# SBUF placement of the packed rotary-query buffer in the MLA stage

A Trainium2 kernel in raw Bass, reviewed for correctness before it was run.

## The reference

~~~python
import math
import jax, jax.numpy as jnp
from jax import lax
import numpy as np
D_MODEL = 2048
BATCH = 1
SEQ = 256
DEPTH = 2
N_MIXERS = 2
N_RET_LAYERS = (DEPTH + 1) // 2
N_POOL_LAYERS = DEPTH // 2
EPS = 1e-6
N_RET_HEADS = 8
RET_QK_DIM = D_MODEL
RET_V_DIM = 2 * D_MODEL
RET_HEAD_QK = RET_QK_DIM // N_RET_HEADS
RET_HEAD_V = RET_V_DIM // N_RET_HEADS
RET_GATE_DIM = RET_V_DIM
RET_IN_COLS = 2 * RET_QK_DIM + RET_V_DIM + RET_GATE_DIM
RET_CHUNK = 128
ROPE_BASE = 10000.0
POOL_WIDTH = 2 * D_MODEL
POOL_WINDOWS = (2, 4, 8, 16)
POOL_GROUPS = len(POOL_WINDOWS)
POOL_GROUP_DIM = POOL_WIDTH // POOL_GROUPS
def rms_norm(x, g):
    xf = x.astype(jnp.float32)
    y = xf * lax.rsqrt(jnp.mean(xf * xf, axis=-1, keepdims=True) + EPS)
    return (y * g.astype(jnp.float32)).astype(x.dtype)
def rope(x, seq_len):
    d = x.shape[-1]
    half = d // 2
    inv = ROPE_BASE ** (-jnp.arange(half, dtype=jnp.float32) / half)
    ang = jnp.arange(seq_len, dtype=jnp.float32)[:, None] * inv[None, :]
    cos = jnp.cos(ang)[None, :, None, :]
    sin = jnp.sin(ang)[None, :, None, :]
    x1, x2 = x[..., :half], x[..., half:]
    return jnp.concatenate([x1 * cos - x2 * sin, x1 * sin + x2 * cos], axis=-1)
def retention_log_decay():
    h = jnp.arange(N_RET_HEADS, dtype=jnp.float32)
    return jnp.log1p(-jnp.exp2(-5.0 - h))
def chunkwise_retention(q, k, v):
    B, S, H, dk = q.shape
    dv = v.shape[-1]
    C = RET_CHUNK
    NC = S // C
    lg = retention_log_decay()
    idx = jnp.arange(C, dtype=jnp.float32)
    diff = idx[:, None] - idx[None, :]
    mask = jnp.where(diff[None] >= 0,
                     jnp.exp(jnp.maximum(diff, 0.0)[None] * lg[:, None, None]), 0.0)
    q_decay = jnp.exp((idx[None, :] + 1.0) * lg[:, None])
    k_decay = jnp.exp((C - 1.0 - idx[None, :]) * lg[:, None])
    chunk_decay = jnp.exp(C * lg)
    def to_chunks(t):
        return t.reshape(B, NC, C, H, t.shape[-1]).transpose(1, 0, 3, 2, 4)
    qc, kc, vc = to_chunks(q), to_chunks(k), to_chunks(v)
    def body(state, inp):
        qi, ki, vi = inp
        scores = jnp.einsum('bhid,bhjd->bhij', qi, ki) * mask[None]
        inner = jnp.einsum('bhij,bhje->bhie', scores, vi)
        cross = jnp.einsum('bhid,bhde->bhie', qi * q_decay[None, :, :, None], state)
        new_state = (chunk_decay[None, :, None, None] * state
                     + jnp.einsum('bhjd,bhje->bhde', ki * k_decay[None, :, :, None], vi))
        return new_state, inner + cross
    state0 = jnp.zeros((B, H, dk, dv), jnp.float32)
    _, out = lax.scan(body, state0, (qc, kc, vc))
    return out.transpose(1, 0, 3, 2, 4).reshape(B, S, H, dv)
def retention_layer(x, g_norm, w_in, gn, w_out):
    B, S, _ = x.shape
    h = rms_norm(x, g_norm)
    p = h @ w_in
    q, k, v, z = jnp.split(p, [RET_QK_DIM, 2 * RET_QK_DIM, 2 * RET_QK_DIM + RET_V_DIM], axis=-1)
    q = rope(q.astype(jnp.float32).reshape(B, S, N_RET_HEADS, RET_HEAD_QK), S)
    k = rope(k.astype(jnp.float32).reshape(B, S, N_RET_HEADS, RET_HEAD_QK), S) * (RET_HEAD_QK ** -0.5)
    v = v.astype(jnp.float32).reshape(B, S, N_RET_HEADS, RET_HEAD_V)
    o = chunkwise_retention(q, k, v)
    mu = jnp.mean(o, axis=-1, keepdims=True)
    var = jnp.mean(jnp.square(o - mu), axis=-1, keepdims=True)
    o = ((o - mu) * lax.rsqrt(var + EPS)).reshape(B, S, RET_V_DIM) * gn.astype(jnp.float32)
    o = o.astype(x.dtype) * jax.nn.silu(z)
    return o @ w_out
def pooling_layer(x, g_norm, w_in, w_grp, b_grp, scale, w_out):
    B, S, _ = x.shape
    h = rms_norm(x, g_norm)
    p = h @ w_in
    u, z = jnp.split(p, [POOL_WIDTH], axis=-1)
    u = u.reshape(B, S, POOL_GROUPS, POOL_GROUP_DIM)
    uf = u.astype(jnp.float32)
    cs = jnp.concatenate([jnp.zeros((B, 1, POOL_GROUPS, POOL_GROUP_DIM), jnp.float32),
                          jnp.cumsum(uf, axis=1)], axis=1)
    t = jnp.arange(S)
    pooled = []
    for gi, w in enumerate(POOL_WINDOWS):
        lo = jnp.maximum(t + 1 - w, 0)
        cnt = jnp.minimum(t + 1, w).astype(jnp.float32)[None, :, None]
        win_sum = cs[:, 1:, gi] - jnp.take(cs[:, :, gi], lo, axis=1)
        pooled.append(win_sum / cnt)
    pooled = jnp.stack(pooled, axis=2)
    mix = (pooled - uf).astype(x.dtype)
    mix = jnp.einsum('bsgc,gcd->bsgd', mix, w_grp) + b_grp
    mix = mix.reshape(B, S, POOL_WIDTH) * scale
    return (mix * jax.nn.silu(z)) @ w_out
def first_inputs(seed: int = 0) -> dict:
    key = jax.random.key(seed)
    ks = jax.random.split(key, 13)
    f32 = jnp.float32
    nr, npl = N_RET_LAYERS, N_POOL_LAYERS
    return {
        "x": jax.random.normal(ks[0], (BATCH, SEQ, D_MODEL), f32),
        "ret_norm": 1.0 + 0.05 * jax.random.normal(ks[1], (nr, D_MODEL), f32),
        "ret_w_in": jax.random.normal(ks[2], (nr, D_MODEL, RET_IN_COLS), f32) * D_MODEL ** -0.5,
        "ret_gn": 1.0 + 0.05 * jax.random.normal(ks[3], (nr, RET_V_DIM), f32),
        "ret_w_out": jax.random.normal(ks[4], (nr, RET_V_DIM, D_MODEL), f32) * RET_V_DIM ** -0.5,
        "pool_norm": 1.0 + 0.05 * jax.random.normal(ks[5], (npl, D_MODEL), f32),
        "pool_w_in": jax.random.normal(ks[6], (npl, D_MODEL, 2 * POOL_WIDTH), f32) * D_MODEL ** -0.5,
        "pool_w_grp": jax.random.normal(ks[7], (npl, POOL_GROUPS, POOL_GROUP_DIM, POOL_GROUP_DIM), f32) * POOL_GROUP_DIM ** -0.5,
        "pool_b_grp": 0.01 * jax.random.normal(ks[8], (npl, POOL_GROUPS, POOL_GROUP_DIM), f32),
        "pool_scale": 1.0 + 0.1 * jax.random.normal(ks[9], (npl, POOL_WIDTH), f32),
        "pool_w_out": jax.random.normal(ks[10], (npl, POOL_WIDTH, D_MODEL), f32) * POOL_WIDTH ** -0.5,
        "final_norm": 1.0 + 0.05 * jax.random.normal(ks[11], (D_MODEL,), f32),
    }
def first_block(x, ret_norm, ret_w_in, ret_gn, ret_w_out, pool_norm, pool_w_in,
              pool_w_grp, pool_b_grp, pool_scale, pool_w_out, final_norm):
    h = x
    for i in range(DEPTH):
        j = i // N_MIXERS
        if i % N_MIXERS == 0:
            h = h + retention_layer(h, ret_norm[j], ret_w_in[j], ret_gn[j], ret_w_out[j])
        else:
            h = h + pooling_layer(h, pool_norm[j], pool_w_in[j], pool_w_grp[j],
                                  pool_b_grp[j], pool_scale[j], pool_w_out[j])
    return rms_norm(h, final_norm)
DEPTH_2 = 1
Q_BLOCK = 128
ROPE_THETA = 10000.0
NORM_EPS = 1e-6
MLA_HEADS = 8
MLA_NOPE_DIM = 128
MLA_ROPE_DIM = 64
MLA_V_DIM = 128
MLA_Q_LORA = 512
MLA_KV_LORA = 256
MLA_OUT = MLA_HEADS * MLA_V_DIM
DIFF_HEADS = 4
DIFF_HEAD_DIM = 128
DIFF_V_DIM = 2 * DIFF_HEAD_DIM
DIFF_W = DIFF_HEADS * 2 * DIFF_HEAD_DIM
DIFF_OUT = DIFF_HEADS * DIFF_V_DIM
MIX_WIDTH = MLA_OUT + DIFF_OUT
IN_SPLITS = (MLA_Q_LORA, MLA_KV_LORA, MLA_ROPE_DIM, DIFF_W, DIFF_W, DIFF_W)
IN_WIDTH = sum(IN_SPLITS)
MEM_TOKENS = 256
X_HEADS = 4
X_HEAD_DIM = 128
X_WIDTH = X_HEADS * X_HEAD_DIM
FFN_HIDDEN = int(math.ceil(8 * D_MODEL / 3 / 256) * 256)
def rms_norm_2(x, g, eps=NORM_EPS):
    xf = x.astype(jnp.float32)
    y = xf * lax.rsqrt(jnp.mean(xf * xf, axis=-1, keepdims=True) + eps)
    return (y * g.astype(jnp.float32)).astype(x.dtype)
def rope_tables(positions, dim):
    inv_freq = ROPE_THETA ** (-jnp.arange(0, dim, 2, dtype=jnp.float32) / dim)
    ang = positions.astype(jnp.float32)[..., None] * inv_freq
    return jnp.cos(ang), jnp.sin(ang)
def apply_rope(t, cos, sin):
    shp = cos.shape[:2] + (1,) * (t.ndim - 3) + cos.shape[-1:]
    c, s = cos.reshape(shp), sin.reshape(shp)
    half = t.shape[-1] // 2
    t1 = t[..., :half].astype(jnp.float32)
    t2 = t[..., half:].astype(jnp.float32)
    return jnp.concatenate([t1 * c - t2 * s, t1 * s + t2 * c], axis=-1).astype(t.dtype)
def _to_blocks(t):
    b, s = t.shape[:2]
    return jnp.moveaxis(t.reshape((b, s // Q_BLOCK, Q_BLOCK) + t.shape[2:]), 1, 0)
def _from_blocks(t):
    t = jnp.moveaxis(t, 0, 1)
    return t.reshape((t.shape[0], t.shape[1] * t.shape[2]) + t.shape[3:])
def mla_attention(q_nope, q_rope, k_nope, k_rope, v):
    scale = (MLA_NOPE_DIM + MLA_ROPE_DIM) ** -0.5
    def block(qs):
        qn_b, qr_b = qs
        s = (jnp.einsum('bqhd,bkhd->bhqk', qn_b, k_nope)
             + jnp.einsum('bqhr,bkr->bhqk', qr_b, k_rope))
        p = jax.nn.softmax(s.astype(jnp.float32) * scale, axis=-1).astype(v.dtype)
        return jnp.einsum('bhqk,bkhd->bqhd', p, v)
    return _from_blocks(lax.map(block, (_to_blocks(q_nope), _to_blocks(q_rope))))
def diff_attention(q1, q2, k1, k2, v, lam):
    scale = DIFF_HEAD_DIM ** -0.5
    def block(qs):
        q1_b, q2_b = qs
        p1 = jax.nn.softmax(jnp.einsum('bqhd,bkhd->bhqk', q1_b, k1).astype(jnp.float32) * scale, axis=-1)
        p2 = jax.nn.softmax(jnp.einsum('bqhd,bkhd->bhqk', q2_b, k2).astype(jnp.float32) * scale, axis=-1)
        p = (p1 - lam * p2).astype(v.dtype)
        return jnp.einsum('bhqk,bkhe->bqhe', p, v)
    return _from_blocks(lax.map(block, (_to_blocks(q1), _to_blocks(q2))))
def second_inputs(seed: int = 0) -> dict:
    key = jax.random.key(seed)
    ks = iter(jax.random.split(key, 40))
    def dense(shape):
        return jax.random.normal(next(ks), shape, jnp.float32) * (shape[-2] ** -0.5)
    def gain(n):
        return 1.0 + 0.02 * jax.random.normal(next(ks), (DEPTH_2, n), jnp.float32)
    x = jax.random.normal(next(ks), (BATCH, SEQ, D_MODEL), jnp.float32)
    mem = jax.random.normal(next(ks), (BATCH, MEM_TOKENS, D_MODEL), jnp.float32)
    offsets = jax.random.randint(next(ks), (BATCH, 1), 0, 1024, dtype=jnp.int32)
    positions = jnp.arange(SEQ, dtype=jnp.int32)[None, :] + offsets
    return {
        "x": x,
        "mem": mem,
        "positions": positions,
        "g_mix": gain(D_MODEL),
        "w_in": dense((DEPTH_2, D_MODEL, IN_WIDTH)),
        "g_q_lat": gain(MLA_Q_LORA),
        "w_uq": dense((DEPTH_2, MLA_Q_LORA, MLA_HEADS * (MLA_NOPE_DIM + MLA_ROPE_DIM))),
        "g_kv_lat": gain(MLA_KV_LORA),
        "w_ukv": dense((DEPTH_2, MLA_KV_LORA, MLA_HEADS * (MLA_NOPE_DIM + MLA_V_DIM))),
        "lambda_q1": 0.1 * jax.random.normal(next(ks), (DEPTH_2, DIFF_HEAD_DIM), jnp.float32),
        "lambda_k1": 0.1 * jax.random.normal(next(ks), (DEPTH_2, DIFF_HEAD_DIM), jnp.float32),
        "lambda_q2": 0.1 * jax.random.normal(next(ks), (DEPTH_2, DIFF_HEAD_DIM), jnp.float32),
        "lambda_k2": 0.1 * jax.random.normal(next(ks), (DEPTH_2, DIFF_HEAD_DIM), jnp.float32),
        "g_diff_sub": gain(DIFF_V_DIM),
        "w_out": dense((DEPTH_2, MIX_WIDTH, D_MODEL)),
        "g_xattn": gain(D_MODEL),
        "g_mem": gain(D_MODEL),
        "w_xq": dense((DEPTH_2, D_MODEL, X_WIDTH)),
        "w_xk": dense((DEPTH_2, D_MODEL, X_WIDTH)),
        "w_xv": dense((DEPTH_2, D_MODEL, X_WIDTH)),
        "w_xo": dense((DEPTH_2, X_WIDTH, D_MODEL)),
        "g_ffn": gain(D_MODEL),
        "w_gate": dense((DEPTH_2, D_MODEL, FFN_HIDDEN)),
        "w_up": dense((DEPTH_2, D_MODEL, FFN_HIDDEN)),
        "w_down": dense((DEPTH_2, FFN_HIDDEN, D_MODEL)),
        "g_final": 1.0 + 0.02 * jax.random.normal(next(ks), (D_MODEL,), jnp.float32),
    }
def second_block(x, mem, positions, g_mix, w_in, g_q_lat, w_uq, g_kv_lat, w_ukv,
              lambda_q1, lambda_k1, lambda_q2, lambda_k2, g_diff_sub, w_out,
              g_xattn, g_mem, w_xq, w_xk, w_xv, w_xo,
              g_ffn, w_gate, w_up, w_down, g_final):
    b, s, _ = x.shape
    m_len = mem.shape[1]
    cos_r, sin_r = rope_tables(positions, MLA_ROPE_DIM)
    cos_d, sin_d = rope_tables(positions, DIFF_HEAD_DIM)
    split_pts = [int(v) for v in np.cumsum(IN_SPLITS)[:-1]]
    for layer in range(DEPTH_2):
        h = rms_norm_2(x, g_mix[layer])
        proj = h @ w_in[layer]
        c_q, c_kv, k_rope, dq, dk, dv = jnp.split(proj, split_pts, axis=-1)
        q = (rms_norm_2(c_q, g_q_lat[layer]) @ w_uq[layer]).reshape(b, s, MLA_HEADS, MLA_NOPE_DIM + MLA_ROPE_DIM)
        q_nope = q[..., :MLA_NOPE_DIM]
        q_rope = apply_rope(q[..., MLA_NOPE_DIM:], cos_r, sin_r)
        kv = (rms_norm_2(c_kv, g_kv_lat[layer]) @ w_ukv[layer]).reshape(b, s, MLA_HEADS, MLA_NOPE_DIM + MLA_V_DIM)
        k_nope, v_mla = kv[..., :MLA_NOPE_DIM], kv[..., MLA_NOPE_DIM:]
        k_rope = apply_rope(k_rope, cos_r, sin_r)
        out_mla = mla_attention(q_nope, q_rope, k_nope, k_rope, v_mla).reshape(b, s, MLA_OUT)
        dq = apply_rope(dq.reshape(b, s, DIFF_HEADS, 2, DIFF_HEAD_DIM), cos_d, sin_d)
        dk = apply_rope(dk.reshape(b, s, DIFF_HEADS, 2, DIFF_HEAD_DIM), cos_d, sin_d)
        dv = dv.reshape(b, s, DIFF_HEADS, DIFF_V_DIM)
        lambda_init = 0.8 - 0.6 * math.exp(-0.3 * layer)
        lam = (jnp.exp(jnp.sum(lambda_q1[layer].astype(jnp.float32) * lambda_k1[layer].astype(jnp.float32)))
               - jnp.exp(jnp.sum(lambda_q2[layer].astype(jnp.float32) * lambda_k2[layer].astype(jnp.float32)))
               + lambda_init)
        o_diff = diff_attention(dq[..., 0, :], dq[..., 1, :], dk[..., 0, :], dk[..., 1, :], dv, lam)
        o_diff = rms_norm_2(o_diff, g_diff_sub[layer], eps=1e-5) * (1.0 - lambda_init)
        out_diff = o_diff.reshape(b, s, DIFF_OUT)
        x = x + jnp.concatenate([out_mla, out_diff], axis=-1) @ w_out[layer]
        hx = rms_norm_2(x, g_xattn[layer])
        hm = rms_norm_2(mem, g_mem[layer])
        xq = (hx @ w_xq[layer]).reshape(b, s, X_HEADS, X_HEAD_DIM)
        xk = (hm @ w_xk[layer]).reshape(b, m_len, X_HEADS, X_HEAD_DIM)
        xv = (hm @ w_xv[layer]).reshape(b, m_len, X_HEADS, X_HEAD_DIM)
        sc = jnp.einsum('bqhd,bkhd->bhqk', xq, xk).astype(jnp.float32) * (X_HEAD_DIM ** -0.5)
        p = jax.nn.softmax(sc, axis=-1).astype(xv.dtype)
        xo = jnp.einsum('bhqk,bkhd->bqhd', p, xv).reshape(b, s, X_WIDTH)
        x = x + xo @ w_xo[layer]
        hf = rms_norm_2(x, g_ffn[layer])
        x = x + (jax.nn.silu(hf @ w_gate[layer]) * (hf @ w_up[layer])) @ w_down[layer]
    return rms_norm_2(x, g_final)
def setup_inputs(seed=0):
    out = dict(first_inputs(seed))
    for name, value in second_inputs(seed + 1).items():
        if name != "x":
            out[name + "_2"] = value
    return out
def reference(
    x, ret_norm, ret_w_in, ret_gn, ret_w_out, pool_norm, pool_w_in, pool_w_grp, pool_b_grp,
    pool_scale, pool_w_out, final_norm, mem_2, positions_2, g_mix_2, w_in_2, g_q_lat_2, w_uq_2,
    g_kv_lat_2, w_ukv_2, lambda_q1_2, lambda_k1_2, lambda_q2_2, lambda_k2_2, g_diff_sub_2,
    w_out_2, g_xattn_2, g_mem_2, w_xq_2, w_xk_2, w_xv_2, w_xo_2, g_ffn_2, w_gate_2, w_up_2,
    w_down_2, g_final_2,
):
    x = first_block(
        x, ret_norm, ret_w_in, ret_gn, ret_w_out, pool_norm, pool_w_in, pool_w_grp, pool_b_grp,
        pool_scale, pool_w_out, final_norm,
    )
    return second_block(
        x, mem_2, positions_2, g_mix_2, w_in_2, g_q_lat_2, w_uq_2, g_kv_lat_2, w_ukv_2,
        lambda_q1_2, lambda_k1_2, lambda_q2_2, lambda_k2_2, g_diff_sub_2, w_out_2, g_xattn_2,
        g_mem_2, w_xq_2, w_xk_2, w_xv_2, w_xo_2, g_ffn_2, w_gate_2, w_up_2, w_down_2, g_final_2,
    )
_drawn_inputs = setup_inputs
def setup_inputs(seed=0):
    import zlib
    import numpy as np
    out = dict(_drawn_inputs(seed))
    spreads = {}
    factors = {'pool_b_grp': 5.028,
     'g_mix_2': 3.021,
     'g_q_lat_2': 8.0,
     'g_kv_lat_2': 8.0,
     'lambda_k1_2': 8.0,
     'g_diff_sub_2': 4.928,
     'g_xattn_2': 8.0,
     'g_mem_2': 8.0,
     'g_ffn_2': 4.295,
     'g_final_2': 2.738}
    for name, (base, spread) in spreads.items():
        noise = np.random.default_rng([zlib.crc32(name.encode()), seed]).standard_normal(out[name].shape)
        drawn = base * np.exp(spread * noise) if base else spread * noise
        out[name] = __import__('jax').numpy.asarray(drawn.astype(out[name].dtype))
    for name, factor in factors.items():
        out[name] = (out[name] * factor).astype(out[name].dtype)
    return out
~~~

## The kernel before

This version read memory that it had not written, or went out of bounds:

~~~text
RuntimeError: Attempt to read data for sbuf tensor wn (id: 59) accessed memory that's potentially conflicting with
  - qrp (line 87, 
~~~

Parts that the change does not touch are left out, as marked.

~~~python
import math
from contextlib import ExitStack
import concourse.bass as bass
from concourse import mybir
import numpy as np
F32 = mybir.dt.float32
F32R = mybir.dt.float32r
I32 = mybir.dt.int32
ACT = mybir.ActivationFunctionType
ALU = mybir.AluOpType
AXX = mybir.AxisListType.X
P = 128
SEQ = 256
TT = SEQ // P
D = 2048
KT = D // P
NB = 512
UK = 4
RAW = 4
HS = 4
LS = 4
EPS = 1e-6
RET_HEADS, RET_DK, RET_DV = 8, 256, 512
RET_PAIRS = RET_HEADS // 2
POOL_GROUPS, POOL_GW = 4, 1024
POOL_WINDOWS = (2, 4, 8, 16)
FFN = 5632
FC = FFN // NB
MLA_HEADS, MLA_NOPE, MLA_ROPE, MLA_V = 8, 128, 64, 128
Q_LORA, KV_LORA = 512, 256
DIFF_HEADS, DIFF_D, DIFF_V = 4, 128, 256
X_HEADS, X_D = 4, 128
LAMBDA_INIT = 0.8 - 0.6 * math.exp(-0.3 * 0)
COL_CKV, COL_DQ = Q_LORA, Q_LORA + KV_LORA + MLA_ROPE
CKV_N = KV_LORA + MLA_ROPE
G_RET, G_GN, G_POOL, G_PS, G_FN = 0, 16, 48, 64, 96
G_MIX, G_XA, G_MEM, G_FFN, G_QL, G_KVL, G_DF = 0, 16, 32, 48, 64, 68, 70
TWO_PI = 2.0 * math.pi
PI_A = 6.28125
PI_B = float(np.float32(round((TWO_PI - PI_A) * 2 ** 17) / 2 ** 17))
PI_C = float(np.float32(TWO_PI - PI_A - PI_B))
ROUND = 12582912.0
PI_SAFE = 3.1415925
class Pos:
    def __init__(self, at, i=None, step=0):
        self.at, self.i, self.step = at, i, step
    def __add__(self, n):
        return Pos(self.at + n, self.i, self.step)
    def __sub__(self, n):
        return Pos(self.at - n, self.i, self.step)
    def __mod__(self, m):
        assert self.step % m == 0
        return self.at % m
    def __floordiv__(self, m):
        assert self.step % m == 0
        return Pos(self.at // m, self.i, self.step // m)
    def value(self, times=1, plus=0):
        v = self.at * times + plus
        return v if self.i is None else self.i * (self.step * times) + v
class Steps:
    def __init__(self, eng, sem):
        self.eng, self.sem, self.pos = eng, sem, Pos(0)
    def mark(self, ins):
        ins.then_inc(self.sem, 1)
        self.pos = self.pos + 1
    def wait(self):
        self.eng.wait_ge(self.sem, self.pos.value())
    def enter(self, i, first, step):
        self.top, self.step = self.pos.at, step
        self.pos = Pos(self.top - first * step, i, step)
        self.start = self.pos.at
    def leave(self, turns):
        assert self.pos.at - self.start == self.step, (self.pos.at - self.start, self.step)
        self.pos = Pos(self.top + turns * self.step)
def build(nc, x, ret_norm, ret_w_in, ret_gn, ret_w_out, pool_norm, pool_w_in, pool_w_grp, pool_b_grp,
          pool_scale, pool_w_out, final_norm, mem, positions, g_mix, w_in, g_q_lat, w_uq, g_kv_lat,
          w_ukv, lambda_q1, lambda_k1, lambda_q2, lambda_k2, g_diff_sub, w_out, g_xattn, g_mem, w_xq,
          w_xk, w_xv, w_xo, g_ffn, w_gate, w_up, w_down, g_final,
          identity, ret_cos, ret_sin, decay, band, inv_freq, out):
    with ExitStack() as ctx:
        def sb(name, shape, dt=F32):
            return ctx.enter_context(nc.sbuf_tensor(name, shape, dt))
        def sem(name):
            return ctx.enter_context(nc.semaphore(name))
        def stage(*tensors):
            with ExitStack() as st:
                made = [st.enter_context(nc.sbuf_tensor(t[0], t[1], t[2] if len(t) > 2 else F32)) for t in tensors]
            return made
        raw = sb("raw", [P, RAW, 2, 2, NB])
        hi = sb("hi", [P, HS, 2, NB], F32R)
        lo = sb("lo", [P, LS, 2, NB], F32R)
        X = sb("X", [P, TT, D])
        xh, xl = stage(("xh", [P, KT, SEQ], F32R), ("xl", [P, KT, SEQ], F32R))
        qnT, qrT, knT, vm = stage(("qnT", [P, 8, SEQ]), ("qrT", [P, 4, SEQ]), ("knT", [P, 8, SEQ]),
                                  ("vm", [P, TT, 1024]))
        sb("operand_place", [P, 2 * KT * SEQ])
        ah = sb("ah", [P, 8, SEQ], F32R)
        al = sb("al", [P, 8, SEQ], F32R)
        mh, ml = stage(("mh", [P, 8, SEQ], F32R), ("ml", [P, 8, SEQ], F32R))
        grow1, grow2, lamb, invb, ang, turns, arg = stage(
            ("grow1", [P, P]), ("grow2", [P, P]), ("lamb", [P, 4, P]), ("invb", [P, 96]),
            ("ang", [P, TT, 96]), ("turns", [P, 2, TT, 96]), ("arg", [P, 2, TT, 96]))
        sb("mix_place", [P, 2 * 8 * SEQ])
        ident = sb("ident", [P, P])
        gain1 = sb("gain1", [P, P])
        gain2 = sb("gain2", [P, P])
        gain_in = sb("gain_in", [P, KT])
        gain_df = sb("gain_df", [P, 2])
        gain_cur = sb("gain_cur", [P, 8])
        cos2 = sb("cos2", [P, TT, 96])
        sin2 = sb("sin2", [P, TT, 96])
        stat = sb("stat", [P, 128])
        junk = sb("junk", [P, NB])
        krT = sb("krT", [P, 2, SEQ])
        krp = sb("krp", [P, TT, 3 * MLA_ROPE])
        SQ = stat[:, 0:8].rearrange("p (t c) -> p t c", t=TT)
        SS = stat[:, 8:10]
        MS = stat[:, 10:12]
        RS = stat[:, 12:14]
        RSK = stat[:, 14:16]
        R1 = stat[:, 16:18]
        R2 = stat[:, 18:20]
        RM = stat[:, 20:22]
        RQ = stat[:, 22:24]
        RKV = stat[:, 24:26]
        BN = stat[:, 26:38].rearrange("p (t s) -> p t s", t=TT)
        MV = stat[:, 38:46].rearrange("p (h t s) -> p h t s", h=2, t=TT)
        VR = stat[:, 46:50]
        GS = stat[:, 50:54]
        DS = stat[:, 54:62]
        DI = stat[:, 62:70]
        DR = stat[:, 70:78]
        MX = stat[:, 78:86].rearrange("p (n t) -> p n t", n=4)
        SUM = stat[:, 86:94].rearrange("p (n t) -> p n t", n=4)
        RP = stat[:, 94:102].rearrange("p (n t) -> p n t", n=4)
        RL = stat[:, 102:104]
        LSUM = stat[:, 104:106]
        LEXP = stat[:, 106:108]
        NLAM = stat[:, 108:109]
        POSF = stat[:, 110:112]
        TOP = stat[:, 112:114]
        HS2 = stat[:, 114:118].rearrange("p (t s) -> p t s", t=TT)
        DM, DM2 = stat[:, 118:120], stat[:, 120:122]
        posi = sb("posi", [P, TT], I32)
        rqn, rkn, rtmp, rqT, rkT, rv, rz, rg, dec, rcs = stage(
            ("rqn", [P, TT, NB]), ("rkn", [P, TT, NB]), ("rtmp", [P, 2, NB]), ("rqT", [P, 4, SEQ]),
            ("rkT", [P, 4, SEQ]), ("rv", [P, 2, TT, NB]), ("rz", [P, 2, TT, NB]),
            ("rg", [P, 2, TT, NB]), ("dec", [P, 2, SEQ]), ("rcs", [P, 2, TT, P]))
        sT = rkn[:, :, :].rearrange("p t n -> p (t n)")[:, 0:6 * P].rearrange("p (h c) -> p h c", h=2)
        un, pz, pg, bb, bnd = stage(
            ("un", [P, 2, TT, NB]), ("pz", [P, 2, TT, NB]), ("pg", [P, 2, TT, NB]), ("bb", [P, POOL_GW]),
            ("bnd", [P, 3 * P]))
        dqT, dkT, wn, wtmp, dvn, dp, dpT, ckn = stage(
            ("dqT", [P, 8, SEQ]), ("dkT", [P, 8, SEQ]), ("wn", [P, 2, TT, NB]), ("wtmp", [P, 2, NB]),
            ("dvn", [P, TT, 1024]), ("dp", [P, 2, 2, TT, SEQ]), ("dpT", [P, TT, SEQ]), ("ckn", [P, TT, CKV_N]))
        cqn = dqT[:, 0:4, :].rearrange("p a s -> p (a s)").rearrange("p (t n) -> p t n", t=TT)
        don = wn[:, :, :, :].rearrange("p a t n -> p (a t n)").rearrange("p (t n) -> p t n", t=TT)
        fnb = dqT[:, :, :].rearrange("p a s -> p (a s)")
        mp, qn, mtmp, kn, mpT, qrp = stage(
            ("mp", [P, 2, TT, SEQ]), ("qn", [P, 2, TT, 384]), ("mtmp", [P, 2, TT * 2 * MLA_ROPE]),
            ("kn", [P, TT, 2, P]), ("mpT", [P, TT, SEQ]), ("qrp", [P, 2, TT, P]))
        xqn, xqT, xkn, xkT, memn, xv, xp, xpT = stage(
            ("xqn", [P, TT, NB]), ("xqT", [P, X_HEADS, SEQ]), ("xkn", [P, TT, NB]), ("xkT", [P, X_HEADS, SEQ]),
            ("memn", [P, TT, D]), ("xv", [P, TT, X_HEADS * X_D]), ("xp", [P, X_HEADS, TT, SEQ]),
            ("xpT", [P, X_HEADS, TT, SEQ]))
        sg, fg, gfb = stage(("sg", [P, TT, NB]), ("fg", [P, TT, NB]), ("gfb", [P, D]))
        def bank(name):
            return ctx.enter_context(nc.psum_tensor(name, [P, NB], F32))
        pair = [[bank(f"job{p}{t}") for t in range(TT)] for p in range(2)]
        gbank = [bank(f"group{n}") for n in range(2)]
        abank = [bank(f"att{n}") for n in range(2)]
        raw_landed = [sem(f"raw_landed{n}") for n in range(RAW)]
        hi_ready, lo_ready, half_used = sem("hi_ready"), sem("lo_ready"), sem("half_used")
        drained = [sem("drained0"), sem("drained1")]
        group_filled, group_hi, group_done = sem("group_filled"), sem("group_hi"), sem("group_done")
        att_filled, att_read = sem("att_filled"), sem("att_read")
        ident_in = sem("ident_in")
        mem_in, x_in = ([sem(f"{n}_in{c}") for c in range(4)] for n in ("mem", "x"))
        gains0_in = sem("gains0_in")
        gains2_in, gains1_in, tab_in, rcs_in = sem("gains2_in"), sem("gains1_in"), sem("tab_in"), sem("rcs_in")
        dec_in, bb_in, band_in, fn_in, gf_in = sem("dec_in"), sem("bb_in"), sem("band_in"), sem("fn_in"), sem("gf_in")
        rsk_ready, dve_step = sem("rsk_ready"), sem("dve_step")
        squares, inverse, rms_ready, rs_both = sem("squares"), sem("inverse"), sem("rms_ready"), sem("rs_both")
        gn_inverse, gn_ready, gates = sem("gn_inverse"), sem("gn_ready"), sem("gates")
        lam_sums, lam_exp = sem("lam_sums"), sem("lam_exp")
        rope_arg, rope_ready, roped, w_roped, m_roped = (
            sem("rope_arg"), sem("rope_ready"), sem("roped"), sem("w_roped"), sem("m_roped"))
        maxes, probs, o_scaled = sem("maxes"), sem("probs"), sem("o_scaled")
        x_renewed, out_ready, stored = sem("x_renewed"), [sem("out_ready0"), sem("out_ready1")], sem("stored")
        ctx.enter_context(nc.allow_non_contiguous_dma(reason="positions are small"))
        block = ctx.enter_context(nc.Block())
        RU, RJ, RG, RQ_, RA = 0, 0, 8, 8, 3
        def ret_at(i):
            if i is None:
                return Pos(RU), Pos(RJ), Pos(RG), Pos(RQ_), Pos(RA)
            return Pos(RU - 8, i, 32), Pos(RJ - 4, i, 10), Pos(RG - 4, i, 8), Pos(RQ_ - 4, i, 4), Pos(RA, i, 6)
        OUT1_U, OUT1_J = RU - 8 + 32 * RET_PAIRS, RJ - 4 + 10 * RET_PAIRS
        OUT1_G, OUT1_Q = RG - 4 + 8 * RET_PAIRS, RQ_ - 4 + 4 * RET_PAIRS
        PU, PJ, PG, PQ = OUT1_U + 8, OUT1_J + 4, OUT1_G + 12, OUT1_Q + 12
        def pool_at(i):
            if i is None:
                return Pos(PU), Pos(PJ), Pos(PG), Pos(PQ)
            return Pos(PU - 8, i, 28), Pos(PJ - 4, i, 10), Pos(PG - 4, i, 8), Pos(PQ - 4, i, 8)
        OUT2_U, OUT2_J = PU - 8 + 28 * POOL_GROUPS, PJ - 4 + 10 * POOL_GROUPS
        OUT2_G, OUT2_Q = PG - 4 + 8 * POOL_GROUPS, PQ - 4 + 8 * POOL_GROUPS
        WU, WJ, WG, WQ = OUT2_U + 8, OUT2_J + 4, OUT2_G + 12, OUT2_Q + 12
        W_COLS = [COL_DQ + NB * n for n in (0, 2, 1, 3, 4, 5)] + [0, COL_CKV]
        DP_G, CQ_G, CKV_G, KR_G = (WG + 8, WG + 9, WG + 10, WG + 13), WG + 11, WG + 14, WG + 15
        CQ_Q, CKV_Q, DO_Q = WQ, WQ + 2, WQ + 3
        DA = RA + 6 * RET_PAIRS
        S_AT, PV_AT = (0, 2, 5, 8), (4, 7, 10, 11)
        MU, MJ, MG = WU + 32, WJ + 8, WG + 16
        TQ_G, TK_G, DO_G = (MG, MG + 2, MG + 4, MG + 7), (MG + 10, MG + 12, MG + 14, MG + 15), (MG + 6, MG + 9, MG + 11, MG + 13)
        OUTD_U, OUTD_J = MU + 6, MJ + 8
        LG, LQ, LA = MG + 16, WQ + 7, DA + 12
        OUT3_U, OUT3_J, OUT3_G, OUT3_Q = OUTD_U + 8, OUTD_J + 4, LG + 12, LQ + 4
        OUT3_ORDER = [(0, 0), (1, 0), (0, 1), (1, 1), (2, 0), (2, 1), (3, 0), (3, 1)]
        XU, XJ, XA = OUT3_U + 8, OUT3_J + 4, LA + 8
        XKU, XVU = XU + 4, XU + 8
        MEM_G, MEM_Q = OUT3_G + 8, OUT3_Q + 8
        XQ_G, XK_G = MEM_G + 8, MEM_G + 10
        XLG, XLQ = XK_G + 2, MEM_Q + 8
        OUT4_U, OUT4_J, OUT4_G, OUT4_Q = XU + 12, XJ + 3, XLG + 6, XLQ + 2
        FU, FJ, FG, FQ = OUT4_U + 4, OUT4_J + 4, OUT4_G + 8, OUT4_Q + 8
        def ffn_at(i):
            if i is None:
                return Pos(FU), Pos(FJ), Pos(FG), Pos(FQ)
            return Pos(FU - 4, i, 12), Pos(FJ - 4, i, 6), Pos(FG - 2, i, 2), Pos(FQ - 2, i, 2)
        DOWN_U, DOWN_J = FU - 4 + 12 * FC, FJ - 4 + 6 * FC
        DOWN_G, DOWN_Q = FG - 2 + 2 * FC, FQ - 2 + 2 * FC
        SQUARES = [0] + [int(v) for v in np.cumsum([8, 8, 8, 8, 8, 2, 2, 8, 8, 8, 8])]
        def turned_behind(c, units):
            return (2 * units, 3 * units, 4 * units, 4 * units + 1)[c]
        def wait_job(eng, U_end):
            eng.wait_ge(half_used, U_end.value(2))
        def wait_drained(eng, J):
            eng.wait_ge(drained[J % 2], (J // 2).value(plus=1))
        @block.sync
        def _(sp):
            def load(U, src, k=UK, n=NB):
                if not (U.i is None and U.at < RAW):
                    sp.wait_ge(lo_ready, U.value(2, -2 * RAW + 2))
                dst = raw[:, U % RAW].rearrange("p a b n -> p (a b) n")
                if n > NB:
                    dst = raw[:, U % RAW].rearrange("p a b n -> p a (b n)")
                sp.dma_start(dst[:, 0:k, 0:n], src).then_inc(raw_landed[U % RAW], 16)
            def rows(w, k0, col, n=NB, k=UK):
                return w[bass.ds(k0, k * P), bass.ds(col, n)].rearrange("(k p) n -> p k n", p=P)
            w_ret, w_ro, w_pi, w_po = ret_w_in[0], ret_w_out[0], pool_w_in[0], pool_w_out[0]
            w_grp = pool_w_grp[0].rearrange("g k n -> (g k) n")
            def columns(dst, src, c):
                return dst[:, :, NB * c:NB * (c + 1)], src[0].rearrange("(t p) d -> p t d", p=P)[:, :, NB * c:NB * (c + 1)]
            def small_tables():
                for n, table in enumerate((ret_cos, ret_sin)):
                    sp.dma_start(rcs[:, n], table.rearrange("(t p) c -> p t c", p=P)).then_inc(rcs_in, 16)
                for rows_, table, done in (
                        (((G_GN, ret_gn), (G_POOL, pool_norm), (G_PS, pool_scale),
                          (G_FN, final_norm.rearrange("(a n) -> a n", a=1))), grow1, gains1_in),
                        (((G_MIX, g_mix), (G_XA, g_xattn), (G_MEM, g_mem), (G_FFN, g_ffn), (G_QL, g_q_lat),
                          (G_KVL, g_kv_lat), (G_DF, g_diff_sub)), grow2, gains2_in)):
                    for row, g in rows_:
                        g = g.rearrange("a (r c) -> (a r) c", c=P)
                        sp.dma_start(table[row:row + g.shape[0], :], g).then_inc(done, 16)
                for n, v in enumerate((lambda_q1, lambda_k1, lambda_q2, lambda_k2)):
                    sp.dma_start(lamb[:, n, :], v.broadcast_to([P, P])).then_inc(tab_in, 16)
                sp.dma_start(invb[:, :], inv_freq.broadcast_to([P, 96])).then_inc(tab_in, 16)
                sp.dma_start(posi[:, :], positions[0].rearrange("(t p) -> p t", p=P)).then_inc(tab_in, 16)
            def ret_turn(i, first):
                U, _, _, _, A = ret_at(None if first else i)
                h = 0 if first else i
                for c in range(2):
                    for u in range(4):
                        if first and c == 0:
                            sp.dma_start(*columns(X, x, u)).then_inc(x_in[u], 16)
                            if u == 0:
                                sp.dma_start(ident[:, :], identity).then_inc(ident_in, 16)
                        load(U + (4 * c + u), rows(w_ret, 512 * u, h * NB + D * c))
                    if first and c == 0:
                        small_tables()
                    if c == 0:
                        if not first:
                            sp.wait_ge(att_read, (A - 4).value())
                        sp.dma_start(dec[:, :, :], decay[bass.ds(h * 2, 2)].rearrange("h p c -> p h c")).then_inc(dec_in, 16)
                U = U + 8
                if not first:
                    for j in range(4):
                        for u in range(2):
                            load(U + (2 * j + u), rows(w_ro, h * 1024 + (512 * u - 1024), NB * j))
                    U = U + 8
                for c in range(2):
                    for j in range(2):
                        for u in range(4):
                            load(U + (8 * c + 4 * j + u), rows(w_ret, 512 * u, h * 1024 + (2 * D + 2 * D * c + NB * j)))
            ret_turn(0, True)
            with sp.Fori(1, RET_PAIRS) as i:
                ret_turn(i, False)
            for j in range(4):
                for u in range(2):
                    load(Pos(OUT1_U + 2 * j + u), rows(w_ro, (RET_PAIRS - 1) * 1024 + 512 * u, NB * j))
            def pool_turn(i, first):
                U, J, _, _ = pool_at(None if first else i)
                g = 0 if first else i
                for c in range(2):
                    for j in range(2):
                        for u in range(4):
                            load(U + (8 * c + 4 * j + u), rows(w_pi, 512 * u, g * POOL_GW + (2 * D * c + NB * j)))
                    if c == 0:
                        wait_drained(sp, J - 1)
                        sp.dma_start(bnd[:, :], band[bass.ds(g, 1)].rearrange("a p c -> (a p) c")).then_inc(band_in, 16)
                        sp.dma_start(bb[:, :], pool_b_grp[0, bass.ds(g, 1), :].broadcast_to([P, POOL_GW])).then_inc(bb_in, 16)
                U = U + 16
                if not first:
                    for j in range(4):
                        for u in range(2):
                            load(U + (2 * j + u), rows(w_po, g * POOL_GW + (512 * u - POOL_GW), NB * j))
                    U = U + 8
                for j in range(2):
                    for u in range(2):
                        load(U + (2 * j + u), rows(w_grp, g * POOL_GW + 512 * u, NB * j))
            pool_turn(0, True)
            with sp.Fori(1, POOL_GROUPS) as i:
                pool_turn(i, False)
            sp.dma_start(fnb, final_norm.rearrange("(a n) -> a n", a=1).broadcast_to([P, D])).then_inc(fn_in, 16)
            for j in range(4):
                for u in range(2):
                    load(Pos(OUT2_U + 2 * j + u), rows(w_po, (POOL_GROUPS - 1) * POOL_GW + 512 * u, NB * j))
            for j, col in enumerate(W_COLS):
                n = CKV_N if j == 7 else NB
                for u in range(4):
                    load(Pos(WU + 4 * j + u), rows(w_in[0], 512 * u, col, n), n=n)
            for j in range(4):
                load(Pos(MU + j), rows(w_uq[0], 0, 384 * j, 384), n=384)
            for u in range(2):
                load(Pos(MU + 4 + u), rows(w_ukv[0], 0, 2 * NB * u, 2 * NB, k=2), k=2, n=2 * NB)
            for j in range(4):
                for u in range(2):
                    load(Pos(OUTD_U + 2 * j + u), rows(w_out[0], MLA_HEADS * MLA_V + 512 * u, NB * j))
            sp.wait_ge(group_filled, DO_G[3] + 1)
            for c in range(4):
                sp.dma_start(*columns(memn, mem, c)).then_inc(mem_in[c], 16)
            for n, (j, u) in enumerate(OUT3_ORDER):
                load(Pos(OUT3_U + n), rows(w_out[0], 512 * u, NB * j))
            for n, w in enumerate((w_xq, w_xk, w_xv)):
                for u in range(4):
                    load(Pos(XU + 4 * n + u), rows(w[0], 512 * u, 0))
            for j in range(4):
                load(Pos(OUT4_U + j), rows(w_xo[0], 0, NB * j))
            def ffn_turn(i, first):
                U = ffn_at(None if first else i)[0]
                c = 0 if first else i
                for u in range(4):
                    load(U + u, rows(w_gate[0], 512 * u, c * NB))
                if first:
                    sp.wait_ge(half_used, 2 * FU)
                    sp.dma_start(gfb[:, :], g_final.rearrange("(a n) -> a n", a=1).broadcast_to([P, D])).then_inc(gf_in, 16)
                U = U + 4
                if not first:
                    for j in range(4):
                        load(U + j, rows(w_down[0], c * NB - NB, NB * j))
                    U = U + 4
                for u in range(4):
# ... lines 362 to 375 left out
        def _(act):
# ... lines 377 to 435 left out
            def ret_turn(i, first):
                U, J, G, _, _ = ret_at(None if first else i)
# ... lines 438 to 445 left out
                U = U + 4
# ... lines 447 to 453 left out
                U, J = U + 4, J + 1
                if not first:
# ... lines 456 to 460 left out
                    U, J = U + 8, J + 4
# ... lines 462 to 465 left out
                U, J = U + 4, J + 1
# ... lines 467 to 470 left out
                U, J = U + 4, J + 1
# ... lines 472 to 482 left out
                U, J = U + 4, J + 1
# ... lines 484 to 501 left out
            def pool_turn(i, first):
                U, J, G, _ = pool_at(None if first else i)
# ... lines 504 to 508 left out
                U = U + 4
# ... lines 510 to 516 left out
                if not first:
                    G = G + 4
                U, J = U + 4, J + 1
# ... lines 520 to 525 left out
                U, J = U + 4, J + 1
# ... lines 527 to 532 left out
                U, J = U + 4, J + 1
# ... lines 534 to 568 left out
            def diff_out(h):
                A = DA + PV_AT[h]
# ... lines 571 to 576 left out
            for j in range(2, 8):
                J = Pos(WJ + j - 1)
                for u in range(4):
                    split_hi(Pos(WU + 4 * j + u), n=CKV_N if j == 7 else NB)
                    if u == 1:
                        U = Pos(WU + 4 * j)
# ... lines 583 to 598 left out
            def drain_queries(j):
                if j >= 2:
                    act.wait_ge(group_filled, TQ_G[j - 2] + 2)
                drain(Pos(MJ + j), Pos(MU + j + 1), lambda t: qn[:, j % 2, t, :], RQ, n=384)
            def drain_keys(j):
                J = Pos(MJ + 4 + j)
# ... lines 605 to 607 left out
                for t in range(TT):
                    b = pair[J % 2][t][:, :].rearrange("p (h c) -> p h c", h=2)
                    act.activation(kn[:, t], b[:, :, 0:MLA_NOPE], ACT.Copy, scale=RKV[:, t:t + 1])
                    ins = act.activation(vm[:, t, 256 * j:256 * (j + 1)].rearrange("p (h c) -> p h c", h=2),
                                         b[:, :, MLA_NOPE:MLA_NOPE + MLA_V], ACT.Copy, scale=RKV[:, t:t + 1])
# ... lines 613 to 640 left out
            for n in range(11):
# ... lines 642 to 649 left out
                if n < MLA_HEADS:
                    softmax_exp(LA + n, 8 + n, mp[:, n % 2], (MLA_NOPE + MLA_ROPE) ** -0.5)
            turn_tail(Pos(OUT3_U), Pos(OUT3_G), gain2, G_XA, 2, 3)
            def memory_split(c):
# ... lines 654 to 690 left out
            def ffn_turn(i, first):
                U, J, G, _ = ffn_at(None if first else i)
# ... lines 693 to 697 left out
                U = U + 4
                if not first:
# ... lines 700 to 703 left out
                    U = U + 4
# ... lines 705 to 726 left out
        def _(dve):
# ... lines 728 to 854 left out
            def ret_turn(i, first):
                U, J, G, Q, A = ret_at(None if first else i)
                I = Pos(0, None if first else i, 1)
# ... lines 858 to 868 left out
                U = U + 4
                split_lo(U)
                split_lo(U + 1)
                if not first:
                    for k in range(2, 4):
                        group_low(G + k, Q + k, al, ah, 2 * k, gain_cur, 2 * k)
                    G = G + 4
# ... lines 876 to 883 left out
                U, J = U + 4, J + 1
                JK = J
                if not first:
# ... lines 887 to 891 left out
                    U, J = U + 8, J + 4
# ... lines 893 to 905 left out
                U, J = U + 4, J + 1
# ... lines 907 to 914 left out
                U, J = U + 4, J + 1
# ... lines 916 to 924 left out
                U, J = U + 4, J + 1
# ... lines 926 to 935 left out
            RET_STEPS = 6 + 1 + 2 * 4 + 1
# ... lines 937 to 961 left out
            def pool_turn(i, first):
                U, J, G, Q = pool_at(None if first else i)
                I = Pos(0, None if first else i, 1)
# ... lines 965 to 972 left out
                U = U + 4
                split_lo(U)
                split_lo(U + 1)
                if not first:
                    for k in range(2, 4):
                        group_low(G + k, Q + k, al, ah, 2 * k, gain_cur, 2 * k)
                    G, Q = G + 4, Q + 4
                split_lo(U + 2)
                split_lo(U + 3)
                U = U + 4
# ... lines 983 to 987 left out
                U, J = U + 8, J + 4
                if not first:
# ... lines 990 to 994 left out
                    U, J = U + 8, J + 4
# ... lines 996 to 999 left out
                U, JG = U + 2, J
# ... lines 1001 to 1004 left out
                JZ = J - (2 if first else 6)
# ... lines 1006 to 1033 left out
            def rope2(src, tiles, n, half, c0, tmp, dst=None):
                T = tiles.stop - tiles.start
# ... lines 1036 to 1097 left out
            def rope_queries(j):
                wait_drained(dve, Pos(MJ + j))
                v = qn[:, j % 2].rearrange("p t (h c) -> p t h c", h=2)[:, :, :, MLA_NOPE:]
                rope2(v, slice(0, TT), 2, 32, 64, mtmp,
                      dst=qrp[:, j % 2].rearrange("p t (h c) -> p t h c", h=2)).then_inc(m_roped, 1)
            def turned_queries(j):
                group_copy(Pos(TQ_G[j]), qnT[:, 2 * j:2 * j + 2, :])
# ... lines 1105 to 1146 left out
            for n in range(11):
# ... lines 1148 to 1155 left out
                if 2 <= n < MLA_HEADS + 2:
                    h = n - 2
                    group_copy(Pos(LG + 3 * (h // 2) + h % 2), mpT[:, :, :])
                if n < MLA_HEADS:
                    softmax_max(LA + n, 8 + n, (MLA_NOPE + MLA_ROPE) ** -0.5)
                if 1 <= n <= MLA_HEADS:
                    softmax_norm(LA + n - 1, 8 + n - 1, mp[:, (n - 1) % 2]).then_inc(probs, 1)
                if n % 2 == 0 and 2 <= n <= 8:
                    accumulate(Pos(OUTD_J + n // 2 - 1), Pos(OUTD_U + n), n // 2 - 1)
# ... lines 1165 to 1208 left out
            def ffn_turn(i, first):
                U, J, G, Q = ffn_at(None if first else i)
# ... lines 1211 to 1218 left out
                U, J = U + 4, J + 1
                if not first:
# ... lines 1221 to 1224 left out
                    U, J = U + 4, J + 4
# ... lines 1226 to 1259 left out
        def _(pe):
            def unit(U, J, oh, ol, k0, start=False, stop=False, n=NB, groups=None, halves=(0, 1), between=None):
                if start and not (J.i is None and J.at < 2):
                    pe.wait_ge(drained[J % 2], (J // 2).value())
                for h in halves:
# ... lines 1265 to 1268 left out
                    H = U.at * 2 + h
# ... lines 1270 to 1324 left out
            def values(A, hd):
                att_free(A)
                pe.matmul(abank[A % 2][:, :], sT[:, hd, 0:P], rv[:, hd, 0, :], start=True, stop=True).then_inc(att_filled, 1)
                A = A + 1
# ... lines 1329 to 1331 left out
            def ret_turn(i, first):
                U, J, G, _, A = ret_at(None if first else i)
                I = Pos(0, None if first else i, 1)
# ... lines 1335 to 1344 left out
                U, J = U + 4, J + 1
# ... lines 1346 to 1350 left out
                U, J = U + 4, J + 1
                if not first:
# ... lines 1353 to 1356 left out
                    U, J, G = U + 8, J + 4, G + 4
                for j in range(2):
# ... lines 1359 to 1363 left out
                    U, J = U + 4, J + 1
# ... lines 1365 to 1367 left out
                JV = J
                for j in range(2):
# ... lines 1370 to 1376 left out
                    U, J = U + 4, J + 1
# ... lines 1378 to 1413 left out
            def pool_turn(i, first):
                U, J, G, _ = pool_at(None if first else i)
                I = Pos(0, None if first else i, 1)
# ... lines 1417 to 1424 left out
                U, J = U + 4, J + 1
# ... lines 1426 to 1430 left out
                U, J = U + 4, J + 1
                GO = G
                if not first:
                    G = G + 4
                for j in range(2):
# ... lines 1436 to 1442 left out
                    U, J = U + 4, J + 1
                if not first:
# ... lines 1445 to 1448 left out
                    U, J = U + 8, J + 4
# ... lines 1450 to 1464 left out
            def diff_scores(h):
                for c in range(2):
                    A = Pos(DA + S_AT[h] + c)
# ... lines 1468 to 1475 left out
            def diff_values(h):
                pe.wait_ge(group_done, DP_G[h] + 1)
                A = Pos(DA + PV_AT[h])
# ... lines 1479 to 1522 left out
            def turn_queries(j):
                pe.wait_ge(m_roped, j + 1)
                turn(Pos(TQ_G[j]), lambda t, c: qn[:, j % 2, t, 192 * c:192 * c + MLA_NOPE])
                G = Pos(TQ_G[j] + 1)
                group_free(G)
                for t in range(TT):
                    ins = pe.transpose(gbank[G % 2][:, P * t:P * (t + 1)], qrp[:, j % 2, t, :], ident[:, :])
                ins.then_inc(group_filled, 1)
            def turn_keys(j):
                wait_drained(pe, Pos(MJ + 4 + j))
                turn(Pos(TK_G[j]), lambda t, c: kn[:, t, c, :])
            def turn_diff_out(h):
                pe.wait_ge(o_scaled, h + 1)
# ... lines 1536 to 1580 left out
            def behind_output(n):
                if 2 <= n < MLA_HEADS + 2:
                    head_values(LG, n - 2, mpT, lambda h, kk: vm[:, kk, MLA_V * h:MLA_V * (h + 1)])
                if 0 <= n < 2:
                    turn_keys(n + 2)
                if 1 <= n <= MLA_HEADS:
                    head_probs(LG, 4, n - 1, mp)
                if n + 1 < MLA_HEADS:
                    if n % 2:
# ... lines 1590 to 1633 left out
            def ffn_turn(i, first):
                U, J, G, _ = ffn_at(None if first else i)
# ... lines 1636 to 1643 left out
                U, J = U + 4, J + 1
                if not first:
                    for j in range(4):
                        unit(U + j, J + j, ah, al, 0, start=True, stop=True, groups=G if j == 0 else None)
                    U, J = U + 4, J + 4
# ... lines 1649 to 1657 left out
_INS = ["x", "ret_norm", "ret_w_in", "ret_gn", "ret_w_out", "pool_norm", "pool_w_in", "pool_w_grp",
# ... lines 1659 to 1687 left out
def kernel(**inputs):
# ... lines 1689 to 1695 left out
    for name, a in given:
        arrays[f"in_{name}"] = a
        args.append(nc.dram_tensor(f"in_{name}", a.shape, _mybir.dt.from_np(a.dtype), kind="ExternalInput").ap())
    args.append(nc.dram_tensor("out_0", (1, SEQ, D), _mybir.dt.float32, kind="ExternalOutput").ap())
# ... lines 1700 to 1703 left out
~~~

## The change

The MLA stage packs the rotated 64-wide rope parts of two query heads side by side in `qrp`, so that one 128-wide transpose per token tile fills a slot of `qrT`. The overlaid `stage(...)` lists let phases that do not overlap in time share the same bytes. This version takes `qrp` out of the MLA overlay and gives it a permanent allocation beside `krp`. The diff-attention result, held in `wn` through its view `don`, then keeps its bytes while the MLA queries are already being rotated.

~~~diff
--- before.py
+++ after.py
@@ -111,8 +111,9 @@
         sin2 = sb("sin2", [P, TT, 96])
         stat = sb("stat", [P, 128])
         junk = sb("junk", [P, NB])
         krT = sb("krT", [P, 2, SEQ])
+        qrp = sb("qrp", [P, 2, TT, P])
         krp = sb("krp", [P, TT, 3 * MLA_ROPE])
         SQ = stat[:, 0:8].rearrange("p (t c) -> p t c", t=TT)
         SS = stat[:, 8:10]
         MS = stat[:, 10:12]
@@ -155,11 +156,11 @@
             ("dvn", [P, TT, 1024]), ("dp", [P, 2, 2, TT, SEQ]), ("dpT", [P, TT, SEQ]), ("ckn", [P, TT, CKV_N]))
         cqn = dqT[:, 0:4, :].rearrange("p a s -> p (a s)").rearrange("p (t n) -> p t n", t=TT)
         don = wn[:, :, :, :].rearrange("p a t n -> p (a t n)").rearrange("p (t n) -> p t n", t=TT)
         fnb = dqT[:, :, :].rearrange("p a s -> p (a s)")
-        mp, qn, mtmp, kn, mpT, qrp = stage(
+        mp, qn, mtmp, kn, mpT = stage(
             ("mp", [P, 2, TT, SEQ]), ("qn", [P, 2, TT, 384]), ("mtmp", [P, 2, TT * 2 * MLA_ROPE]),
-            ("kn", [P, TT, 2, P]), ("mpT", [P, TT, SEQ]), ("qrp", [P, 2, TT, P]))
+            ("kn", [P, TT, 2, P]), ("mpT", [P, TT, SEQ]))
         xqn, xqT, xkn, xkT, memn, xv, xp, xpT = stage(
             ("xqn", [P, TT, NB]), ("xqT", [P, X_HEADS, SEQ]), ("xkn", [P, TT, NB]), ("xkT", [P, X_HEADS, SEQ]),
             ("memn", [P, TT, D]), ("xv", [P, TT, X_HEADS * X_D]), ("xp", [P, X_HEADS, TT, SEQ]),
             ("xpT", [P, X_HEADS, TT, SEQ]))
~~~

## The check

The check is the build for the chip, then a run in the instruction-level simulator with its race detector on. The run must end, and the outputs must be finite and agree with the reference within bounds. The ways it can end:

A. it passes
B. a data race: two accesses to the same memory (SBUF, PSUM or DRAM) that nothing orders, a PSUM bank conflict among them
C. a semaphore race: a wait that different increments can meet, or an increment or clear that is not ordered with a wait and can change what the wait sees
D. deadlock or hang: instructions wait on each other for ever, whether the build finds the cycle, the simulator stops, or the run times out
E. NaN or inf turns up in an output or on the way
F. wrong values: finite, but they differ from the reference by more than the check allows
G. a read of memory that was never written or still holds another tile's data, or an access out of bounds
H. the build refuses the kernel: no space, an operand or instruction that the hardware rules do not allow, or a check of the builder such as low-precision accumulation
I. the chip stops the program with an error

## The review, before the run

**The reported conflict.** In the diff overlay, `dqT` takes bytes 0–8191, `dkT` 8192–16383 and `wn` 16384–24575. In the old MLA overlay, `mp` takes 0–4095, `qn` to 10239, `mtmp` to 12287, `kn` to 14335, `mpT` to 16383, and `qrp` 16384–18431. So `qrp` sat on the first 2 KiB of `wn`, which is `don` for tile 0, heads 0 and 1.

The schedule makes that overlap live. `TQ_G` starts at MG, while `DO_G` is MG+6, +9, +11 and +13. With `qrp` gone, the MLA overlay ends at 16384, exactly where `wn` begins.

**Remaining MLA overlays.** `mp` lies on `cqn` (`dqT[:, 0:4]`). `qn`, `mtmp`, `kn` and `mpT` lie on the rest of `dqT` and on `dkT`. Those were last read by diff scores and by the c_q transposes, whose groups (`DP_G` up to WG+13, `CQ_G` = WG+11) precede MG in PE order. `qn` is drained only after a later PE job ends. The relative offsets have not moved, because the base of every stage allocated after `posi` shifts by the same 2048 bytes.

**Capacity, the cost of the change.**
- Large tensors: raw 32 KiB, hi 16, lo 16, X 16, operand_place 32, ah and al 16, mix_place 16. That is 147456 bytes.
- Small tensors padded to 32 bytes, `posi` included: 9376 bytes. The new `qrp` adds 2·2·128·4 = 2048.
- Largest stage, the cross-attention one: 5·4096 + 16384 + 2·8192 = 53248 bytes.
- Total: 212128 bytes. The Trainium skill's SBUF page gives about 208 KiB usable on trn2, or 212992 bytes. Several hundred bytes remain, enough for a few small constants. It is tight, but it fits.

**Reuse of the two `qrp` halves.** DVE writes `qrp[:, j % 2]`. PE reads it after `pe.wait_ge(m_roped, j + 1)`. For j ≥ 2, DVE first runs `wait_drained(dve, Pos(MJ + j))`. ACT made that drain after `act.wait_ge(group_filled, TQ_G[j - 2] + 2)`. That count covers both the nope group and the rope group of j−2, so the old half has been transposed. The write-after-read is ordered transitively. The same chain protects `qn`.

**Group numbering.** `TQ_G` with its +1 partners takes offsets 0–5, 7 and 8. `DO_G` takes 6, 9, 11 and 13. `TK_G` takes 10, 12, 14 and 15. All sixteen are used once and LG = MG+16. The head groups `LG + 3 * (h // 2) + h % 2`, with one output group per pair, fill LG to LG+11, and OUT3_G = LG+12.

**Jobs and units.** There are four query jobs and four key jobs, so OUTD_J = MJ+8. There are four plus two units, so OUTD_U = MU+6. `accumulate` at n = 2, 4, 6, 8 waits for OUTD_U+2 up to +8. These agree.

**Later overlays.** `memn` covers `wn`, `wtmp` and part of `dvn`. Its load waits `group_filled >= DO_G[3] + 1`, after the last `don` transpose. The other cross-attention buffers are written from jobs behind OUT3, after the MLA heads. `qrT`, `qnT`, `knT` and `vm` total 28672 bytes, inside the 32768 of `operand_place`.

**Shapes and unwritten bytes.** The view `(h c)` with h=2 makes c=64, and rope uses half=32. All 128 columns of each `qrp` tile are therefore written before the transpose. PSUM holds 4+2+2 = 8 banks, unchanged.

**Least trust.** The earlier stop came in the MLA/diff stretch, so the simulator has not been seen to run the code behind it. The MLA head pipeline and everything after it rest on constants that agree on paper, with several waits not shown. The thin SBUF margin is second.

A 0.73, B 0.06, C 0.02, D 0.03, E 0.01, F 0.05, G 0.05, H 0.04, I 0.01

Forecast: A.

## The result

The version passed the check. It also gave the right result on a Trainium2 chip.

## Why

**The pair of runs decides the cause.** The version before stopped on a read of `wn` whose bytes conflicted with `qrp`. The change only moves `qrp`: one line adds `qrp = sb("qrp", [P, 2, TT, P])`, and the `stage(...)` list loses its last entry. The version after passes the simulator, and one run on a Trainium2 chip was right.

**Why the old place was live.** Within its overlay `wn` starts at 8192 + 8192 = 16384 bytes per partition. In the old list the five earlier tensors (4096 + 6144 + 2048 + 2048 + 2048) also add up to 16384, so `qrp` covered the first 2048 bytes of `wn`. Through `don` those are heads 0 and 1 of tile 0. The rope transposes that read `qrp` fill groups MG+1, +3, +5 and +8, while the `don` transposes in `DO_G` fill MG+6, +9, +11 and +13. The rotations therefore ran while `don` still had readers. Now the MLA list ends exactly where `wn` begins.

**Why moving it does not break the rest.** Every phase overlay allocated after `posi` shifts by the same 2048 bytes, so overlaps among them keep their offsets. The price is space. Fixed tensors need 147456 + 9376 + 2048 bytes and the largest overlay, cross-attention, needs 53248, giving 212128. The Trainium skill's SBUF page gives about 208 KiB usable, which is 212992. A further permanent 2 KiB buffer would exceed that by this count (not run).

**Why the two halves of `qrp` are safe.** DVE writes half `j % 2` only after `wait_drained(dve, Pos(MJ + j))`. For j of 2 or more, ACT makes that drain behind `act.wait_ge(group_filled, TQ_G[j - 2] + 2)`. For j = 2 the wait is for MG+2, so groups MG (nope) and MG+1 (rope) are both full. PE reads the half after `pe.wait_ge(m_roped, j + 1)`. A wait with `+ 1` would by itself cover only the nope group; whether the drain's wait on the PE job would still order the rope transpose of j−2 before the next rotation depends on lines left out (not run).

**Why another spot in the overlay would have been risky.** In the cross-attention list `memn` starts at 16384 and is 16384 long. It is loaded once `sp.wait_ge(group_filled, DO_G[3] + 1)` passes, that is at MG+14, while the MLA heads use groups from LG = MG+16 on. Reordering the list so that `qrp` stays inside and `mpT` falls past 16384 would put `mpT` under that load (not run). The last read of `qrp`, group MG+8, comes before MG+14, so the `memn` load was never its problem.

**What the evidence does not settle.** The tool message is cut, so it does not show which instruction read `wn`, nor whether it found further conflicts. The order of the query jobs against the last diff scores, on which `qn` over `dqT` and `dkT` rests, stands partly in lines left out. As printed, it is vouched for by the passing runs, not by the code shown. The allocator's exact free space is not printed.

## On a chip

A simulator pass alone is no proof for the chip; here one chip run was also right, which supports the version without proving every timing. This rests on the stated result; no tool message shown reports the chip's timing or the free SBUF.

## The review in hindsight

The forecast was right. The deciding step was working out byte offsets for both overlays and comparing them with the group numbers: `qrp` sat on the first 2 KiB of `wn`, `TQ_G` and `DO_G` interleave, and the MLA overlay now ends at 16384, "exactly where `wn` begins". That explains the earlier stop and shows that the change removes it.

The capacity count was the other needed step, because the fix trades overlap for space. It gave 212128 bytes against about 212992, and the build accepted the kernel.

One sentence was firmer than its support. The review said that the last readers of `dqT` and `dkT` precede MG "in PE order" by their groups. Group numbers order the transposes that fill the group banks, but the diff scores go to the attention banks. Their place against the query jobs depends on lines left out. The pass bears the claim out, but the count did not prove it.

## What to carry to other kernels

When phases share bytes through overlaid allocations, write down each tensor's byte range and its first write and last read in schedule order; a buffer that starts early for the next phase must not lie on a result the old phase has yet to consume. When a buffer is moved out of an overlay, recount the whole SBUF with the largest overlay included, and check that the other overlays keep their relative offsets. Before reordering inside an overlay instead, check the prefetch loads of the phase after it as well.
